# A change to a kernel

A Trainium2 kernel in Tile for eight cores. Each change is traced through the code before it is run; then its result is given, and at the end why.

## The inputs

From the reference program:

~~~python
D_MODEL = 1024
BATCH = 1
SEQ = 1024
DEPTH = 2
N_A = max(1, DEPTH // 2)
N_B = DEPTH - N_A
D_CONV = D_MODEL
CONV_K = 3
N_HEADS = 16
HEAD_DIM = D_MODEL // N_HEADS
D_ATTN = N_HEADS * HEAD_DIM
Q_BLOCK = 128
EPS = 1e-6
kernel_name = "yoco_shortconv_stickbreaking_adaln"
_drawn_inputs = setup_float32
def setup_float32(seed: int = 0) -> dict:
    key = jax.random.key(0)
    ks = jax.random.split(key, 20)
    D = D_MODEL
    nrm = lambda k, shape, s: jax.random.normal(k, shape, jnp.float32) * s
    return {
        "x": nrm(ks[0], (BATCH, SEQ, D), 1.0),
        "c": nrm(ks[1], (BATCH, D), 1.0),
        "a_mod_w": nrm(ks[2], (N_A, D, 3 * D), 0.02),
        "a_mod_b": nrm(ks[3], (N_A, 3 * D), 0.01),
        "a_norm_g": 1.0 + nrm(ks[4], (N_A, D), 0.02),
        "a_w_in": nrm(ks[5], (N_A, D, 4 * D_CONV), D ** -0.5),
        "a_conv_w": nrm(ks[6], (N_A, CONV_K, D_CONV), CONV_K ** -0.5),
        "a_w_out": nrm(ks[7], (N_A, D_CONV, D), D_CONV ** -0.5),
        "kv_mod_w": nrm(ks[8], (D, 2 * D), 0.02),
        "kv_mod_b": nrm(ks[9], (2 * D,), 0.01),
        "kv_norm_g": 1.0 + nrm(ks[10], (D,), 0.02),
        "w_kv": nrm(ks[11], (D, 2 * D_ATTN), D ** -0.5),
        "b_mod_w": nrm(ks[12], (N_B, D, 3 * D), 0.02),
        "b_mod_b": nrm(ks[13], (N_B, 3 * D), 0.01),
        "b_norm_g": 1.0 + nrm(ks[14], (N_B, D), 0.02),
        "b_w_qz": nrm(ks[15], (N_B, D, 2 * D_ATTN), D ** -0.5),
        "b_w_out": nrm(ks[16], (N_B, D_ATTN, D), D_ATTN ** -0.5),
        "final_norm_g": 1.0 + nrm(ks[17], (D,), 0.02),
    }
def setup_float32(seed=0):
    import zlib
    import numpy as np
    out = dict(_drawn_inputs(seed))
    spreads = {}
    factors = {'a_mod_b': 3.91,
     'a_norm_g': 3.72,
     'kv_mod_b': 8.0,
     'kv_norm_g': 8.0,
     'b_mod_b': 8.0,
     'b_norm_g': 8.0,
     'final_norm_g': 2.885}
    for name, (base, spread) in spreads.items():
        noise = np.random.default_rng([zlib.crc32(name.encode()), seed]).standard_normal(out[name].shape)
        drawn = base * np.exp(spread * noise) if base else spread * noise
        out[name] = __import__('jax').numpy.asarray(drawn.astype(out[name].dtype))
    for name, factor in factors.items():
        out[name] = (out[name] * factor).astype(out[name].dtype)
    return out
def setup_inputs():
    return {k: jnp.asarray(v).astype(jnp.bfloat16) for k, v in setup_float32(0).items()}
~~~

## The kernel

This version passes the check below. Parts that the changes do not touch are left out, as marked.

~~~python
from concourse import mybir, bass
AF = mybir.ActivationFunctionType
OP = mybir.AluOpType
AX = mybir.AxisListType
bf = mybir.dt.bfloat16
f16 = mybir.dt.float16
f32 = mybir.dt.float32
RG = [list(range(8))]
EPS = 1e-6
def input_shard_spec():
    ax = ("core_a", "core_b", "hbm")
    return {
# ... lines 13 to 19 left out
def kernel(tc, ins, outs):
    nc = tc.nc
    ins = {k: t[tuple(slice(None) for _ in t.shape)] for k, t in ins.items()}
    PS = bass.MemoryType.PSUM
    with (
        tc.tile_pool(name="sb", bufs=1) as sb,
        tc.tile_pool(name="wk", bufs=2) as wk,
        tc.tile_pool(name="pbig", bufs=2, space=PS) as pbig,
        tc.tile_pool(name="pt", bufs=2, space=PS) as pt,
        tc.tile_pool(name="pm", bufs=1, space=PS) as pmm,
        tc.manual_schedule(),
    ):
# ... lines 32 to 34 left out
        def bulk(dst, src, depth=3):
            d = nc.sync.dma_start(out=dst, in_=src)
            if len(queue) >= depth:
                tc.add_manual_dep(
                    d.ins, queue[-depth].ins.name,
                    mybir.DependencyInfo(mybir.DependencyClass.Sync, mybir.DependencyReason.DATA),
                    reason="bounds the transfers in flight",
                )
            queue.append(d)
            return d
# ... lines 45 to 48 left out
        warm0 = sb.tile([1, 1], f32, name="warm0")
        nc.vector.memset(warm0[:], 0.0)
# ... lines 51 to 53 left out
        nc.scalar.activation(warm0[:], warm0[:], AF.Silu)
        vecs = sb.tile([16, 128], bf, name="vecs")
        vecs2 = sb.tile([16, 128], bf, name="vecs2")
        nc.scalar.dma_start(out=vecs[0:8, :], in_=rows8(ins["c"][0]))
        bmoda = sb.tile([1, 384], bf, name="bmoda")
        nc.scalar.dma_start(out=bmoda[:], in_=ins["a_mod_b"])
        nc.scalar.dma_start(out=vecs[8:16, :], in_=rows8(ins["a_norm_g"][0]))
        wam = sb.tile([128, 8, 384], bf, name="wam", tag="s6")
        amw = kxn(ins["a_mod_w"][0])
        for k0, k1 in ((0, 3), (3, 6), (6, 8)):
            bulk(wam[:, k0:k1], amw[:, k0:k1])
        pid = nc.sync.partition_id()
        hh = (pid >> 2).with_bounds(min_val=0, max_val=1)
        g4 = (pid & 3).with_bounds(min_val=0, max_val=3)
        xtt = sb.tile([128, 4, 1024], bf, name="xtt", tag="s8x")
        xh = sb.tile([4, 1024], bf, name="xh")
        def load_x(s, j):
            bulk(xtt[:, 2 * s + j, :], x[bass.ds(hh * 256 + (512 * s + 128 * j), 128), :])
        wins = [sb.tile([128, 8, 2, 256], bf, name=f"win{i}", tag=("s8a", "s8b")[i]) for i in range(2)]
        winv = ins["a_w_in"][0].rearrange("(a p) (g c) -> p a g c", p=128, g=4)
        def load_win(i, j):
            src = (2, 1, 3, 0)[2 * i + j]
            for k0 in (0, 4):
                bulk(wins[i][:, k0:k0 + 4, j], winv[:, k0:k0 + 4, src, bass.ds(g4 * 256, 256)])
        load_x(0, 0)
        load_x(0, 1)
        load_win(0, 0)
        load_win(0, 1)
        load_x(1, 0)
        load_x(1, 1)
        nc.sync.dma_start(out=xh[0:2, :], in_=x[bass.ds(hh * 254, 2), :])
        nc.sync.dma_start(out=xh[2:4, :], in_=x[bass.ds(hh * 256 + 510, 2), :])
        cwr = sb.tile([3, 256], bf, name="cwr")
        nc.sync.dma_start(out=cwr[:], in_=ins["a_conv_w"][0][:, bass.ds(g4 * 256, 256)])
        load_win(1, 0)
        load_win(1, 1)
        wkm = sb.tile([128, 8, 640], bf, name="wkm")
        kmw = kxn(ins["kv_mod_w"])
        bmw = kxn(ins["b_mod_w"][0])
        nc.sync.dma_start(out=vecs2[0:8, :], in_=rows8(ins["kv_norm_g"]))
        nc.sync.dma_start(out=vecs2[8:16, :], in_=rows8(ins["b_norm_g"][0]))
# ... lines 95 to 104 stand in the diff
        wao = sb.tile([128, 8, 1024], bf, name="wao", tag="s16")
        aow = kxn(ins["a_w_out"][0])
        for o in range(4):
            for k0 in (0, 4):
                bulk(wao[:, k0:k0 + 4, o * 256:(o + 1) * 256], aow[:, k0:k0 + 4, o * 256:(o + 1) * 256])
# ... lines 110 to 118 stand in the diff
            nc.sync.dma_start(
                out=gfin[c * 32:(c + 1) * 32, :],
                in_=ins["final_norm_g"][c * 256:(c + 1) * 256].unsqueeze(0).broadcast_to([32, 256]),
            )
        ident = sb.tile([128, 128], bf, name="ident")
        nc.gpsimd.memset(ident[:], 0.0)
        nc.gpsimd.affine_select(
            out=ident[:], in_=ident[:], compare_op=OP.not_equal, fill=1.0, base=0,
            pattern=[[-1, 128]], channel_multiplier=1,
        )
        identh = sb.tile([128, 128], f16, name="identh")
        nc.gpsimd.tensor_copy(identh[:], ident[:])
        mneg = sb.tile([128, 128], bf, name="mneg")
        nc.gpsimd.memset(mneg[:], 0.0)
        nc.gpsimd.affine_select(
            out=mneg[:], in_=mneg[:], compare_op=OP.is_ge, fill=-1e30, base=-1,
            pattern=[[-1, 128]], channel_multiplier=1,
        )
        mhalf = sb.tile([128, 1], f32, name="mhalf")
        nc.gpsimd.memset(mhalf[:], -0.5)
        ones = sb.tile([128, 128], f32, name="ones")
        nc.gpsimd.memset(ones[:], 1.0)
        onesq = sb.tile([128, 128], bf, name="onesq")
        nc.gpsimd.memset(onesq[:], 1.0)
        onesb = sb.tile([128, 2], bf, name="onesb")
        nc.gpsimd.memset(onesb[:, 0:1], 1.0)
        nc.gpsimd.memset(onesb[:, 1:2], 0.0)
        zero1 = sb.tile([128, 1], f32, name="zero1")
        nc.gpsimd.memset(zero1[:], 0.0)
        quad = sb.tile([128, 4, 32], f32, name="quad")
        nc.gpsimd.tensor_tensor(quad[:, 0], ident[:, 0:32], ident[:, 32:64], OP.add)
        nc.gpsimd.tensor_tensor(quad[:, 1], ident[:, 64:96], ident[:, 96:128], OP.add)
        nc.gpsimd.tensor_tensor(quad[:, 0], quad[:, 0], quad[:, 1], OP.add)
        for c in range(1, 4):
            nc.gpsimd.tensor_copy(quad[:, c], quad[:, 0])
        def keep_warm(n):
            ps = pmm.tile([128, 512], f32, name="mm")
            for _ in range(n):
                nc.tensor.matmul(ps[:], ident[:], idle[:], start=True, stop=True)
        flags = sb.tile([128, 8], f32, name="flags")
        nc.gpsimd.memset(flags[:, 0:4], 0.0)
        nc.gpsimd.memset(flags[:, 4:8], 1.0)
        def rstd_of(ssq, n, name):
            ms = wk.tile([n, 1], f32, name=f"ms{name}")
            nc.vector.tensor_scalar(ms[:], ssq, 1.0 / 1024, EPS, op0=OP.mult, op1=OP.add)
            r = wk.tile([n, 1], f32, name=f"r{name}")
            nc.gpsimd.tensor_tensor(r[:], ms[:], mhalf[0:n, :], OP.pow)
            return r
        def hilo(src, shape, name):
            hl = sb.tile([*shape, 2], bf, name=name)
            nc.vector.tensor_copy(hl[..., 0], src)
            nc.vector.tensor_tensor(hl[..., 1], src, hl[..., 0], OP.subtract)
            return hl
        def interleave(*gens):
            gens = list(gens)
            while gens:
                gens = [g for g in gens if next(g, g) is not g]
        def opened(dsts):
            cm = tc.collective(replica_groups=RG, shared_outs=dsts, sems=len(dsts))
            cc = cm.__enter__()
            left = [len(dsts)]
            def sender(k):
                def send(src, **pattern):
                    inc = cc.remote_dma_broadcast_einops(dsts[k], src, remote_sem=cc.sems[k], **pattern)
                    cc.wait_inc(cc.sems[k], inc, acquire=[dsts[k]])
                    left[0] -= 1
                    if not left[0]:
                        cm.__exit__(None, None, None)
                return send
            return [sender(k) for k in range(len(dsts))]
# ... lines 189 to 196 stand in the diff
        SCATTER = dict(rearrange="R p S f -> S p R f")
        vc = sb.tile([128, 38], f32, name="vc")
        fl = sb.tile([128, 1], f32, name="fl")
        nc.vector.tensor_copy(fl[:], flags[:, bass.ds(vid, 1)])
        keep_warm(5)
        pv = pt.tile([128, 64], bf, name="t")
        nc.tensor.transpose(pv[:, 0:8], vecs[0:8, :], ident[0:8, 0:8])
        sc = sb.tile([128, 8], f32, name="sc")
        nc.scalar.activation(sc[:], pv[:, 0:8], AF.Silu)
        sc2 = hilo(sc[:], [128, 8], "sc2")
        keep_warm(3)
        def modulate(w, nblk, bias, name, send):
            ps = pt.tile([128, nblk, 2], f32, name="t")
            for j in range(nblk):
                for k in range(8):
                    nc.tensor.matmul(ps[:, j, :], w[:, k, j * 128:(j + 1) * 128], sc2[:, k, :], start=(k == 0), stop=False)
# ... lines 213 to 222 stand in the diff
        gatea = moda[:, 16:24]
        hT = sb.tile([128, 8, 516], bf, name="hT", tag="s8h")
        def normed(rows, n):
            junk = wk.tile([n, 1024], bf, name="junk")
            ssq = wk.tile([n, 1], f32, name="ssqx")
            nc.scalar.activation(junk[:], rows, AF.Square, accum_out=ssq[:])
            r = wk.tile([n, 1], f32, name="rx")
            nc.gpsimd.tensor_scalar(r[:], ssq[:], 1024 * EPS, None, op0=OP.add)
            nc.gpsimd.tensor_tensor(r[:], r[:], mhalf[0:n, :], OP.pow)
            xn = wk.tile([n, 1024], bf, name="xn")
            nc.vector.tensor_scalar(xn[:], rows, r[:], 32.0, op0=OP.mult, op1=OP.mult)
            return xn
        def modulated(dst, src, k):
            if k < 4:
                nc.scalar.activation(dst, src, AF.Identity, scale=gsa[:, k:k + 1], bias=sha[:, k:k + 1])
            else:
                nc.vector.tensor_scalar(dst, src, gsa[:, k:k + 1], sha[:, k:k + 1], op0=OP.mult, op1=OP.add)
        def transposed_x(p, xn):
# ... lines 241 to 256 stand in the diff
            ph = pmm.tile([128, 2, 2, 4], f32, name="po")
            for j in range(2):
                for cb in range(2):
                    for k in range(8):
                        nc.tensor.matmul(
                            ph[:, j, cb, :], wins[0][:, k, j, cb * 128:cb * 128 + 128], hT[:, k, 0:4],
                            start=(k == 0), stop=(k == 7),
                        )
            uh = sb.tile([128, 2, 4], f32, name="uh")
            nc.vector.tensor_copy(uh[:], ph[:, 0])
            ch = sb.tile([128, 2, 4], f32, name="ch")
# ... lines 268 to 282 stand in the diff
            nc.scalar.copy(u[:], p1[:, 0])
            nc.vector.tensor_tensor(
                cu[:, s, :, 2:258], p1[:, 1].rearrange("p (a b) -> p a b", a=2), u[:].rearrange("p (a b) -> p a b", a=2), OP.mult
# ... lines 286 to 298 stand in the diff
            yr = yrs[s]
            for o in range(4):
                for k in range(8):
                    nc.tensor.matmul(
                        px[:, o, :], wao[:, k, (half * 4 + o) * 128:(half * 4 + o + 1) * 128],
                        yr[:].rearrange("p (a g) c t -> p g c a t", a=2)[:, k // 2, k % 2], start=(k == 0), stop=(k == 7)
                    )
        sqs = [sb.tile([128, 8, 64], bf, name=f"sq{s}") for s in range(2)]
        def residual(px, s, half):
            o = slice(half * 4, half * 4 + 4)
            x1 = x1T[s]
            for j in range(4):
                k = half * 4 + j
                nc.vector.scalar_tensor_tensor(
                    x1[:, k], px[:, j], gatea[:, k:k + 1], xoT[:, k, s * 64:(s + 1) * 64], OP.mult, OP.add
# ... lines 314 to 327 stand in the diff
        def send_x(s, prb, send):
            xn1 = wk.tile([128, 8, 64], bf, name="xn1", tag="k1")
            last_xn1[0] = nc.vector.tensor_tensor(xn1[:], x1T[s][:], prb[:].unsqueeze(1).broadcast_to([128, 8, 64]), OP.mult)
            send(xn1[:].rearrange("p k t -> p (k t)"), **GATHER)
        keep_warm(5)
        p0a = pt.tile([128, 4, 256], bf, name="t")
        p0b = pt.tile([128, 4, 256], bf, name="t")
        xn0 = normed(xtt[:, 0, :], 128)
        xn1 = normed(xtt[:, 1, :], 128)
        pv2 = pmm.tile([128, 64], bf, name="po")
        nc.tensor.transpose(pv2[:, 0:16], vecs[0:16, :], ident[0:16, 0:16])
        nc.vector.tensor_copy(vc[:, 8:16], pv2[:, 8:16])
        for j, xn in ((0, xn0), (1, xn1)):
            for k in (4, 0, 5, 1, 6, 2, 7, 3):
                p = p0a if k < 4 else p0b
                nc.tensor.transpose(p[:, k % 4, j * 128:j * 128 + 128], xn[:, k * 128:(k + 1) * 128], ident[:])
        keep_warm(3)
        nc.vector.scalar_tensor_tensor(gsa[:], moda[:, 8:16], 1.0, vc[:, 8:16], OP.add, OP.mult)
        for k in range(8):
            modulated(hT[:, k, 4:260], (p0a if k < 4 else p0b)[:, k % 4, :], k)
        xn2 = normed(xtt[:, 2, :], 128)
        xn3 = normed(xtt[:, 3, :], 128)
        xnh = normed(xh[:], 4)
        p1 = pbig.tile([128, 2, 512], f32, name="big")
        proj_a(p1, 0, (0, 1), 0)
        gated_c(0, p1)
        p2 = pt.tile([128, 8, 128], bf, name="t")
        transposed_x(p2, xn2)
        p3 = pt.tile([128, 8, 128], bf, name="t")
        transposed_x(p3, xn3)
        ph = pmm.tile([128, 8, 4], bf, name="po")
        for k in range(8):
            nc.tensor.transpose(ph[:, k, :], xnh[:, k * 128:(k + 1) * 128], ident[0:4, 0:4])
        hh1 = sb.tile([128, 8, 4], f32, name="hh1")
        nc.vector.tensor_tensor(hh1[:], ph[:], gsa[:].unsqueeze(2).broadcast_to([128, 8, 4]), OP.mult)
        nc.vector.tensor_tensor(hT[:, :, 0:4], hh1[:], sha.unsqueeze(2).broadcast_to([128, 8, 4]), OP.add)
        pv3 = pmm.tile([128, 64], bf, name="mm")
# ... lines 365 to 372 stand in the diff
                if j == 0:
# ... lines 374 to 398 stand in the diff
        nc.scalar.copy(xoT[:], po[:])
# ... lines 400 to 413 stand in the diff
                scale = (gsb if g < 2 else gsk)[:, k:k + 1]
                if eng is nc.scalar:
# ... lines 416 to 425 stand in the diff
                tc.add_manual_dep(
                    d.ins, after.ins.name,
                    mybir.DependencyInfo(mybir.DependencyClass.Sync, mybir.DependencyReason.DATA),
# ... lines 429 to 473 stand in the diff
                if nfold[0] < 16:
                    k, c = nfold[0] // 2, nfold[0] % 2
# ... lines 476 to 483 stand in the diff
        nc.gpsimd.memset(vT[:, 0:1], 0.0)
        dvT = sb.tile([128, 1024], f16, name="dvT")
        dv = sb.tile([128, 8, 128], f16, name="dv")
        zs = sb.tile([128, 1024], f32, name="zs")
        ps_z, sgz = {}, {}
        def project(ps, h, g):
            cols = slice(h * 512, h * 512 + 512)
            for k in range(8):
                if k == 4:
                    yield
                rhs = xall[h][:, :, k, :].rearrange("p r (a t) -> p a r t", a=2)
                nc.tensor.matmul(ps[:], wpf[:, g, k, :], rhs, start=(k == 0), stop=(k == 7))
            bias = b2[:, g:g + 1]
            if g == 0:
                nc.scalar.activation(qT[:, cols], ps[:], AF.Identity, bias=bias)
            elif g == 2:
                nc.scalar.activation(kT[:, cols], ps[:], AF.Identity, bias=bias)
            elif g == 3:
                c0 = h * 512
                nc.scalar.activation(vT[:, c0 + 1:c0 + 513], ps[:], AF.Identity, bias=bias)
            else:
                ps_z[h], sgz[h] = ps, wk.tile([128, 512], f32, name="sgz", tag="u")
                nc.scalar.activation(sgz[h][:], ps[:], AF.Sigmoid, bias=bias)
        def turn_v(h):
            c0 = h * 512
            p = pt.tile([128, 4, 128], f16, name="t")
            for j in range(4):
                nc.tensor.transpose(p[:, j, :], dvT[:, c0 + j * 128:c0 + (j + 1) * 128], identh[:])
            nc.scalar.copy(dv[:, h * 4:h * 4 + 4, :], p[:])
        sbuf = [sb.tile([128, 2, 1024], f32, name=f"sbuf{i}", tag=("s8a", "s8b")[i]) for i in range(2)]
        Pt = sb.tile([128, 3, 2, 1024], f16, name="Pt", tag="s8x")
        aTb = sb.tile([128, 2, 2, 8, 128], f16, name="aTb", tag="s8h")
        falls = sb.tile([128, 4, 8, 256], bf, name="falls", tag="s16")
        gTs = [sb.tile([128, 8, 32], bf, name=f"gT{h}") for h in range(4)]
        grs = [sb.tile([128, 8, 32], bf, name=f"gr{h}") for h in range(4)]
        ORDER = (3, 2, 5, 4, 7, 6, 1, 0)
        def weigh(i):
            u = ORDER.index(i)
            n = 128 * (i + 1)
            zt = [pbig.tile([128, 1024], f32, name="big") for _ in range(2)]
            for c0 in range(0, n, 512):
# ... lines 525 to 527 left out
                    rows = slice(e * 64, e * 64 + 64)
                    nc.tensor.matmul(zt[e][:, c0:c1], qT[rows, i * 128:(i + 1) * 128], kT[rows, c0:c1], start=True, stop=not last)
                if last:
                    for e in range(2):
                        nc.tensor.matmul(zt[e][:, n - 128:n], ident[:], mneg[:], start=False, stop=True)
            for e in range(2):
                nc.scalar.activation(sbuf[u % 2][:, e, 0:n], zt[e][:, 0:n], AF.Sigmoid, scale=-0.125)
        def stick(i, e):
            u = ORDER.index(i)
            n = 128 * (i + 1)
            P, s = Pt[:, u % 3, e, 0:n], sbuf[u % 2][:, e, 0:n]
            nc.vector.tensor_tensor_scan(P[:, ::-1], s[:, ::-1], zero1[:].broadcast_to([128, n]), 1.0, OP.mult, OP.add)
            nc.gpsimd.affine_select(
                out=P[:, n - 128:n], in_=P[:, n - 128:n], compare_op=OP.is_ge, fill=0.0, base=-1,
                pattern=[[-1, 128]], channel_multiplier=1,
            )
        def turn(i):
            u = ORDER.index(i)
            for e in range(2):
                P = Pt[:, u % 3, e, :]
                p = pt.tile([128, 8, 128], f16, name="t")
                for j in range(i + 1):
                    nc.tensor.transpose(p[:, j, :], P[:, j * 128:(j + 1) * 128], identh[:])
                nc.scalar.copy(aTb[:, u % 2, e, 0:i + 1, :], p[:, 0:i + 1, :])
        def apply(i):
            u = ORDER.index(i)
            po = pmm.tile([128, 128], f32, name="po")
            nc.tensor.matmul(po[:], identh[:], vT[:, i * 128:(i + 1) * 128], start=True, stop=False)
            for j in range(i + 1):
                for e in range(2):
                    rows = slice(e * 64, e * 64 + 64)
                    nc.tensor.matmul(po[rows, :], dv[:, j, rows], aTb[:, u % 2, e, j, :], start=False, stop=(j == i))
            pos[i] = po
        pos = {}
        def gate(i):
            po = pos.pop(i)
            S0 = (i % 2) * 4
            nc.vector.tensor_tensor(
# ... lines 566 to 572 stand in the diff
            fall = falls[:, n]
            ps = (pbig if slot == "big" else pmm).tile([128, 256], f32, name=slot)
            for k in range(8):
                for c in range(4):
                    nc.tensor.matmul(
                        ps[c * 32:c * 32 + 32, :], gr[:, k, :], wbo[:, k, c * 256:c * 256 + 256], start=(k == 0), stop=False,
                        tile_position=(0, c * 32),
                    )
            for j in range(2):
                for q in range(2):
                    for c in range(4):
                        nc.tensor.matmul(
                            ps[c * 32:c * 32 + 32, j * 128:(j + 1) * 128], x1hl[s][:, c * 2 + j, a * 32:a * 32 + 32, q], ident[:],
                            start=False, stop=(j == 1 and q == 1), tile_position=(0, c * 32),
                        )
            junk = wk.tile([128, 256], bf, name="junk2", tag="junk")
            ssq = wk.tile([128, 1], f32, name="ssqf")
            nc.scalar.activation(junk[:], ps[:], AF.Square, accum_out=ssq[:])
            yield
            pss = pt.tile([128, 1], f32, name="t")
            nc.tensor.matmul(pss[:], quad[:].rearrange("p a b -> p (a b)"), ssq[:], start=True, stop=True)
            r = rstd_of(pss[:], 128, "f")
            yield
            fin = wk.tile([128, 256], bf, name="fin")
            nc.vector.scalar_tensor_tensor(fin[:], ps[:], r[:], gfin[:], OP.mult, OP.mult)
            senders[4 + n](fin[:], **GATHER)
            ov = out.rearrange("(n r t) f -> n t r f", n=4, r=8)
            for c in range(4):
                (nc.scalar if n == 0 and c % 2 else nc.sync).dma_start(
# ... lines 602 to 607 stand in the diff
                key = arg[0:2]
# ... lines 609 to 614 stand in the diff
            elif op == "S":
                nc.vector.scalar_tensor_tensor(zs[:, i * 512:i * 512 + 512], ps_z[i][:], b2[:, 1:2], sgz[i][:], OP.add, OP.mult)
            elif op == "V":
                turn_v(i)
            elif op == "Z":
                weigh(i)
            elif op == "C":
                stick(i, int(arg[1]))
            elif op == "T":
                turn(i)
            elif op == "A":
                apply(i)
            elif op == "g":
                gate(i)
            elif op == "X":
                senders[i](gTs[i][:], **SCATTER)
            elif op == "F":
                if i not in parts:
                    parts[i] = finish(i, arg[2:])
                next(parts[i], None)
            elif op == "K":
# ... lines 636 to 645 stand in the diff
~~~

## The check

Each version is built for the chip and then run in the instruction-level simulator with its race detector on. The run must end, and the outputs must be finite and agree with the reference within bounds. A version can fail by a data race, a semaphore race, a deadlock, NaN or inf, wrong values, a read of memory that it has not written, or a refusal by the build. The simulator fills memory that was never written with NaN and refuses most reads of bytes that still belong to an earlier tile. Tile gives a tile its slot at its first write; tiles of one tag take their slots in the order in which the code first writes them, while other ready work may be reordered; a deadlock over slots is found when the kernel is built. The race detector takes semaphore waits and drains, with what follows from them, as order. Queue order serves between TensorE's matmuls and transposes, except in the row-tile case below; on another engine it does not order a compute instruction's write after an earlier compute instruction's read, whatever the distance. It also counts as data races, when nothing orders them, two engines on one PSUM bank and 32-partition quadrant, reads included; two matmuls from different row tiles of one tiling mode into one bank and quadrant; and two Pool instructions in which different Q7 cores both read or both write the same 16 partitions, the cores being counted from each operand's start partition. A wait on an engine's compute instruction covers its earlier compute instructions. Most reads of SBUF or PSUM bytes last written under another tensor's name are refused, padding included.

## Change 1, to the kernel above

~~~diff
--- before.py
+++ after.py
@@ -95,10 +95,6 @@
         bmodb = sb.tile([1, 640], bf, name="bmodb")
         nc.sync.dma_start(out=bmodb[:, 0:256], in_=ins["kv_mod_b"].unsqueeze(0))
         nc.sync.dma_start(out=bmodb[:, 256:640], in_=ins["b_mod_b"])
-        for k0 in (0, 4):
-            bulk(wkm[:, k0:k0 + 4, 0:256], kmw[:, k0:k0 + 4])
-        for k0, k1 in ((0, 3), (3, 6), (6, 8)):
-            bulk(wkm[:, k0:k1, 256:640], bmw[:, k0:k1])
         xo = sb.tile([128, 1024], bf, name="xo")
         for s in range(4):
             nc.sync.dma_start(out=xo[32 * s:32 * s + 32, :], in_=x[bass.ds(pid * 32 + 256 * s, 32), :])
@@ -110,9 +106,14 @@
         wp = sb.tile([128, 8, 4, 128], bf, name="wp")
         wqv = ins["b_w_qz"][0].rearrange("(a p) (g c) -> p a g c", p=128, g=2)
         wkv = ins["w_kv"].rearrange("(a p) (g c) -> p a g c", p=128, g=2)
+        for k0 in (0, 4):
+            bulk(wkm[:, k0:k0 + 4, 0:256], kmw[:, k0:k0 + 4])
+        for k0, k1 in ((0, 3), (3, 6), (6, 8)):
+            bulk(wkm[:, k0:k1, 256:640], bmw[:, k0:k1])
         for g in (2, 0, 3, 1):
             v = wqv[:, :, g] if g < 2 else wkv[:, :, g - 2]
-            bulk(wp[:, :, g], v[:, :, bass.ds(pid * 128, 128)])
+            for k0 in (0, 4):
+                bulk(wp[:, k0:k0 + 4, g], v[:, k0:k0 + 4, bass.ds(pid * 128, 128)])
         wbo = sb.tile([128, 8, 1024], bf, name="wbo")
         gfin = sb.tile([128, 256], bf, name="gfin")
         for c in range(4):
@@ -189,8 +190,8 @@
         yrs = [sb.tile([128, 8, 2, 32], bf, name=f"yr{h}") for h in range(2)]
         xall = [sb.tile([128, 8, 8, 64], bf, name=f"xall{h}") for h in range(2)]
         modall = [sb.tile([128, 8, n], f32, name=f"modall{n}") for n in (3, 5)]
-        send_mod1, send_y0, send_mod2, send_y1, send_x0, send_x1 = opened(
-            [modall[0][:], yrs[0][:].rearrange("p r c t -> p r (c t)"), modall[1][:], yrs[1][:].rearrange("p r c t -> p r (c t)")]
+        send_mod1, send_mod2, send_y0, send_y1, send_x0, send_x1 = opened(
+            [t[:] for t in modall] + [t[:].rearrange("p r c t -> p r (c t)") for t in yrs]
             + [t[:].rearrange("p r k t -> p r (k t)") for t in xall]
         )
         GATHER = dict(repeat="R p f -> S p R f")
@@ -213,10 +214,12 @@
                 nc.tensor.matmul(
                     ps[:, j, :], bias[0:1, j * 128:(j + 1) * 128], onesb[0:1, :], start=False, stop=True
                 )
+                yield
             m = sb.tile([128, nblk], f32, name=name)
             nc.vector.tensor_reduce(m[:], ps[:], axis=AX.X, op=OP.add)
             send(m[:], **GATHER)
-        modulate(wam, 3, bmoda, "moda", send_mod1)
+        for _ in modulate(wam, 3, bmoda, "moda", send_mod1):
+            pass
         moda = modall[0][:].rearrange("p r j -> p (r j)")
         gsa = sb.tile([128, 8], f32, name="gsa")
         sha = moda[:, 0:8]
@@ -241,16 +244,15 @@
             for k in range(8):
                 nc.tensor.transpose(p[:, k], xn[:, k * 128:(k + 1) * 128], ident[:])
         xoT = sb.tile([128, 8, 128], bf, name="xoT")
-        cwd = sb.tile([128, 6, 128], bf, name="cwd")
         cu = sb.tile([128, 2, 2, 258], bf, name="cu")
         x1T = [sb.tile([128, 8, 64], f32, name=f"x1T{h}") for h in range(2)]
         x1hl = []
-        def proj_a(ps, i, js, s):
-            for cb in range(2):
+        def proj_a(ps, i, js, s, cbs=(0, 1)):
+            for cb in cbs:
                 for n, k in enumerate((4, 0, 5, 1, 6, 2, 7, 3)):
-                    for j in js:
+                    for j in ((js,) if isinstance(js, int) else js):
                         nc.tensor.matmul(
-                            ps[:, j, cb * 256:cb * 256 + 256], wins[i][:, k, j, cb * 128:cb * 128 + 128],
+                            ps[:, cb * 256:cb * 256 + 256] if isinstance(js, int) else ps[:, j, cb * 256:cb * 256 + 256], wins[i][:, k, j, cb * 128:cb * 128 + 128],
                             hT[:, k, 4 + s * 256:260 + s * 256], start=(n == 0), stop=(n == 7),
                         )
         def halo():
@@ -268,15 +270,17 @@
             nc.vector.tensor_tensor(ch[:], ph[:, 1], uh[:], OP.mult)
             nc.vector.tensor_scalar(cu[:, 0, :, 0:2], ch[:, :, 0:2], fl[:], None, op0=OP.mult)
             nc.vector.tensor_copy(cu[:, 1, :, 0:2], ch[:, :, 2:4])
-        def conv(s, sz):
-            pc = pmm.tile([128, 512], f32, name=("mm", "po")[s])
+        cvs = [sb.tile([128, 2, 256], f32, name=f"cv{s}") for s in range(2)]
+        def conv(s, j):
             for cb in range(2):
-                for j in range(3):
-                    nc.tensor.matmul(
-                        pc[:, cb * 256:cb * 256 + 256], cwd[:, 2 * j + cb], cu[:, s, cb, j:j + 256], start=(j == 0), stop=(j == 2)
-                    )
+                w, src, acc = vc[:, 32 + 2 * j + cb:33 + 2 * j + cb], cu[:, s, cb, j:j + 256], cvs[s][:, cb]
+                if j == 2:
+                    nc.vector.tensor_scalar(acc, src, w, None, op0=OP.mult)
+                else:
+                    nc.vector.scalar_tensor_tensor(acc, src, w, acc, OP.mult, OP.add)
+        def gated_z(s, sz):
             csz = wk.tile([128, 512], f32, name="csz")
-            nc.vector.tensor_tensor(csz[:], pc[:], sz[:], OP.mult)
+            nc.vector.tensor_tensor(csz[:], cvs[s][:].rearrange("p a b -> p (a b)"), sz[:], OP.mult)
             return csz
         def gated_c(s, p1):
             u = wk.tile([128, 512], f32, name="u")
@@ -286,13 +290,13 @@
             )
         def silu_z(p2):
             sz = wk.tile([128, 512], f32, name="sz")
-            nc.scalar.activation(sz[:], p2[:, 0], AF.Silu)
+            nc.scalar.activation(sz[:], p2[:], AF.Silu)
             return sz
         last_y = [None]
         def send_y(s, p2, csz, send):
             y = wk.tile([128, 8, 2, 32], bf, name="y", tag="k1")
             last_y[0] = nc.vector.tensor_tensor(
-                y[:], p2[:, 1].rearrange("p (c S t) -> p S c t", c=2, S=8), csz[:].rearrange("p (c S t) -> p S c t", c=2, S=8), OP.mult
+                y[:], p2[:].rearrange("p (c S t) -> p S c t", c=2, S=8), csz[:].rearrange("p (c S t) -> p S c t", c=2, S=8), OP.mult
             )
             send(y[:].rearrange("p r c t -> p r (c t)"), **SCATTER)
         def out_a(px, s, half):
@@ -314,14 +318,14 @@
                 )
             nc.scalar.activation(sqs[s][:, o], x1[:, o], AF.Square)
         def rstd_1(s):
-            pss = pbig.tile([64, 1], f32, name="big")
+            pss = pt.tile([64, 1], f32, name="t")
             for k in range(8):
                 nc.tensor.matmul(pss[:], sqs[s][:, k, :], onesb[:, 0:1], start=(k == 0), stop=(k == 7))
             return rstd_of(pss[:], 64, "1")
         def spread(r):
             dg = wk.tile([64, 64], f32, name="dg")
             nc.vector.tensor_scalar(dg[:], ident[0:64, 0:64], r[:], None, op0=OP.mult)
-            prb = pbig.tile([128, 64], f32, name="big")
+            prb = pt.tile([128, 64], f32, name="t")
             nc.tensor.matmul(prb[:], ones[0:64, :], dg[:], start=True, stop=True)
             return prb
         last_xn1 = [None]
@@ -365,8 +369,8 @@
         for cb in range(2):
             nc.tensor.transpose(pv3[:, cb * 4:cb * 4 + 3], cwr[:, cb * 128:(cb + 1) * 128], ident[0:3, 0:3])
         nc.vector.tensor_copy(vc[:, 32:38].rearrange("p (j c) -> p c j", c=2), pv3[:, 0:8].rearrange("p (c j) -> p c j", c=2)[:, :, 0:3])
-        pz = pbig.tile([128, 2, 512], f32, name="big")
-        proj_a(pz, 1, (0,), 0)
+        pz = pbig.tile([128, 512], f32, name="big")
+        proj_a(pz, 1, 0, 0)
         for j, p in ((0, p2), (1, p3)):
             for k in range(8):
                 dst, src = hT[:, k, 260 + 128 * j:388 + 128 * j], p[:, k, :]
@@ -374,25 +378,17 @@
                     nc.scalar.activation(dst, src, AF.Identity, scale=gsa[:, k:k + 1], bias=sha[:, k:k + 1])
                 else:
                     nc.vector.tensor_scalar(dst, src, gsa[:, k:k + 1], sha[:, k:k + 1], op0=OP.mult, op1=OP.add)
-        for j in range(6):
-            nc.vector.tensor_scalar(cwd[:, j], ident[:], vc[:, 32 + j:33 + j], None, op0=OP.mult)
         sz0 = silu_z(pz)
+        conv(0, 2)
         halo()
-        proj_a(pz, 1, (1,), 0)
-        csz = conv(0, sz0)
-        send_y(0, pz, csz, send_y0)
+        conv(0, 1)
+        conv(0, 0)
+        pb = pmm.tile([128, 512], f32, name="mm")
+        proj_a(pb, 1, 1, 0)
+        csz = gated_z(0, sz0)
+        send_y(0, pb, csz, send_y0)
         p1 = pbig.tile([128, 2, 512], f32, name="big")
-        proj_a(p1, 0, (0, 1), 1)
-        gated_c(1, p1)
-        modulate(wkm, 5, bmodb, "mod2", send_mod2)
-        mod2 = modall[1]
-        mkv = sb.tile([128, 16], f32, name="mkv")
-        mb = sb.tile([128, 24], f32, name="mb")
-        gsk = sb.tile([128, 8], f32, name="gsk")
-        gsb = sb.tile([128, 8], f32, name="gsb")
-        pz = pbig.tile([128, 2, 512], f32, name="big")
-        proj_a(pz, 1, (0,), 1)
-        sz1 = silu_z(pz)
+        proj_a(p1, 0, (0, 1), 1, (0,))
         po = pt.tile([128, 8, 128], bf, name="t")
         for k in range(8):
             nc.tensor.transpose(po[:, k, :], xo[:, k * 128:(k + 1) * 128], ident[:])
@@ -400,14 +396,39 @@
         pv4 = pt.tile([128, 64], bf, name="t")
         nc.tensor.transpose(pv4[:, 0:16], vecs2[:], ident[0:16, 0:16])
         nc.vector.tensor_copy(vc[:, 16:32], pv4[:, 0:16])
-        csz = conv(1, sz1)
-        proj_a(pz, 1, (1,), 1)
+        px0 = [pmm.tile([128, 4, 64], f32, name=n) for n in ("mm", "po")]
+        out_a(px0[0], 0, 0)
+        residual(px0[0], 0, 0)
+        out_a(px0[1], 0, 1)
+        residual(px0[1], 0, 1)
+        proj_a(p1, 0, (0, 1), 1, (1,))
+        r0 = rstd_1(0)
+        gated_c(1, p1)
+        mods = modulate(wkm, 5, bmodb, "mod2", send_mod2)
+        for _ in range(3):
+            next(mods)
+        prb0 = spread(r0)
+        conv(1, 2)
+        send_x(0, prb0, send_x0)
+        for _ in mods:
+            pass
+        conv(1, 1)
+        conv(1, 0)
+        pz = pbig.tile([128, 512], f32, name="big")
+        proj_a(pz, 1, 0, 1)
+        sz1 = silu_z(pz)
+        nc.scalar.activation(warm0[:], warm0[:], AF.Sigmoid)
+        mod2 = modall[1]
+        mkv = sb.tile([128, 16], f32, name="mkv")
+        mb = sb.tile([128, 24], f32, name="mb")
+        gsk = sb.tile([128, 8], f32, name="gsk")
+        gsb = sb.tile([128, 8], f32, name="gsb")
         nc.vector.tensor_copy(mkv[:].rearrange("p (r j) -> p r j", j=2), mod2[:, :, 0:2])
         nc.vector.tensor_copy(mb[:].rearrange("p (r j) -> p r j", j=3), mod2[:, :, 2:5])
         nc.vector.scalar_tensor_tensor(gsk[:], mkv[:, 8:16], 1.0, vc[:, 16:24], OP.add, OP.mult)
         nc.vector.scalar_tensor_tensor(gsb[:], mb[:, 8:16], 1.0, vc[:, 24:32], OP.add, OP.mult)
-        send_y(1, pz, csz, send_y1)
-        nc.scalar.activation(warm0[:], warm0[:], AF.Sigmoid)
+        pb = pmm.tile([128, 512], f32, name="mm")
+        proj_a(pb, 1, 1, 1)
         wpf = sb.tile([128, 4, 8, 128], bf, name="wpf")
         def fold_p(eng, g, k0, k1):
             for k in range(k0, k1):
@@ -416,10 +437,18 @@
                     eng.mul(wpf[:, g, k], wp[:, k, g], scale)
                 else:
                     eng.tensor_scalar(wpf[:, g, k], wp[:, k, g], scale, None, op0=OP.mult)
+        fold_p(nc.vector, 2, 0, 4)
+        csz = gated_z(1, sz1)
+        fold_p(nc.vector, 2, 4, 8)
+        shk = hilo(mkv[:, 0:8], [128, 8], "shk")
+        shb = hilo(mb[:, 0:8], [128, 8], "shb")
+        send_y(1, pb, csz, send_y1)
         dgk = sb.tile([128, 8, 128], bf, name="dgk")
-        for k in range(8):
-            nc.gpsimd.tensor_scalar(dgk[:, k], ident[:], mb[:, 16 + k:17 + k], None, op0=OP.mult)
+        def gate_diagonals(k0, k1):
+            for k in range(k0, k1):
+                nc.vector.tensor_scalar(dgk[:, k], ident[:], mb[:, 16 + k:17 + k], None, op0=OP.mult)
         grow = sb.tile([128, 1024], bf, name="grow")
+        b2 = sb.tile([128, 4], f32, name="b2")
         def load_wbo(k0, k1, after):
             for k in range(k0, k1):
                 d = nc.sync.dma_start(out=wbo[:, k], in_=ins["b_w_out"][0][k * 128:(k + 1) * 128, :])
@@ -429,45 +458,19 @@
                     reason="keeps the exchange first",
                 )
         load_wbo(0, 4, last_y[0])
-        px = [[pmm.tile([128, 4, 64], f32, name=n) for n in ("mm", "po")], [pt.tile([128, 4, 64], f32, name="t") for _ in range(2)]]
-        out_a(px[0][0], 0, 0)
-        residual(px[0][0], 0, 0)
-        fold_p(nc.scalar, 2, 0, 6)
-        out_a(px[0][1], 0, 1)
-        residual(px[0][1], 0, 1)
-        keep_warm(1)
-        r0 = rstd_1(0)
-        shk = hilo(mkv[:, 0:8], [128, 8], "shk")
-        shb = hilo(mb[:, 0:8], [128, 8], "shb")
-        fold_p(nc.scalar, 2, 6, 8)
-        fold_p(nc.scalar, 0, 0, 5)
-        out_a(px[1][0], 1, 0)
-        prb0 = spread(r0)
-        out_a(px[1][1], 1, 1)
-        send_x(0, prb0, send_x0)
-        residual(px[1][0], 1, 0)
-        residual(px[1][1], 1, 1)
-        pg = pbig.tile([128, 8, 128], f32, name="big")
-        for k in range(8):
-            nc.tensor.matmul(pg[:, k, :], onesq[:], dgk[:, k], start=True, stop=True)
-        r1 = rstd_1(1)
-        nc.scalar.copy(grow[:, 0:512], pg[:, 0:4].rearrange("p a b -> p (a b)"))
-        nc.scalar.copy(grow[:, 512:1024], pg[:, 4:8].rearrange("p a b -> p (a b)"))
-        fold_p(nc.vector, 0, 5, 7)
-        prb1 = spread(r1)
-        pb2 = pbig.tile([128, 4, 2], f32, name="big")
-        b2 = sb.tile([128, 4], f32, name="b2")
-        for g in (2, 0, 3, 1):
+        def shifted(gs):
+            pb2 = pbig.tile([128, 4, 2], f32, name="big")
+            for g in gs:
+                for k in range(8):
+                    nc.tensor.matmul(pb2[:, g, :], wp[:, k, g, :], (shb if g < 2 else shk)[:, k, :], start=(k == 0), stop=(k == 7))
+            for g in gs:
+                nc.vector.tensor_reduce(b2[:, g:g + 1], pb2[:, g:g + 1, :], axis=AX.X, op=OP.add)
+        def gate_rows():
+            pg = pbig.tile([128, 8, 128], f32, name="big")
             for k in range(8):
-                nc.tensor.matmul(pb2[:, g, :], wp[:, k, g, :], (shb if g < 2 else shk)[:, k, :], start=(k == 0), stop=(k == 7))
-        send_x(1, prb1, send_x1)
-        load_wbo(4, 8, last_xn1[0])
-        nc.vector.tensor_reduce(b2[:], pb2[:], axis=AX.X, op=OP.add)
-        fold_p(nc.vector, 0, 7, 8)
-        fold_p(nc.scalar, 3, 0, 4)
-        fold_p(nc.vector, 3, 4, 8)
-        fold_p(nc.vector, 1, 0, 8)
-        keep_warm(2)
+                nc.tensor.matmul(pg[:, k, :], onesq[:], dgk[:, k], start=True, stop=True)
+            nc.scalar.copy(grow[:, 0:512], pg[:, 0:4].rearrange("p a b -> p (a b)"))
+            nc.scalar.copy(grow[:, 512:1024], pg[:, 4:8].rearrange("p a b -> p (a b)"))
         nfold = [0]
         def fold(eng, n):
             for _ in range(n):
@@ -476,8 +479,6 @@
                     nfold[0] += 1
                     w = wbo[:, k, c * 512:(c + 1) * 512]
                     eng.tensor_tensor(w, w, grow[:, c * 512:(c + 1) * 512], OP.mult)
-        for s in range(2):
-            x1hl.append(hilo(x1T[s][:], [128, 8, 64], f"x1hl{s}"))
         qkv = sb.tile([128, 2, 1024], bf, name="qkv")
         qT, kT = qkv[:, 0, :], qkv[:, 1, :]
         vT = sb.tile([128, 1025], f16, name="vT")
@@ -566,7 +567,7 @@
                 gTs[i // 2][:, S0:S0 + 4, :], po[:].rearrange("p (S t) -> p S t", t=32),
                 zs[:, i * 128:(i + 1) * 128].rearrange("p (S t) -> p S t", t=32), OP.mult,
             )
-        senders = opened([g[:] for g in grs] + [falls[:, n] for n in range(4)])
+        senders = []
         def finish(n, slot):
             s, a = n // 2, n % 2
             gr = grs[n]
@@ -602,6 +603,7 @@
                     out=ov[n, :, :, c * 256:(c + 1) * 256], in_=fall[c * 32:c * 32 + 32],
                 )
         parts = {}
+        px1 = []
         def step(op, arg):
             i = int(arg[0]) if arg else 0
             if op == "P":
@@ -609,6 +611,27 @@
                 if key not in parts:
                     parts[key] = project(pmm.tile([128, 512], f32, name=arg[3:]), i, int(arg[1]))
                 next(parts[key], None)
+            elif op == "B":
+                shifted([int(c) for c in arg])
+            elif op == "w":
+                fold_p(nc.scalar if arg[3] == "a" else nc.vector, i, int(arg[1]), int(arg[2]))
+            elif op == "O":
+                if i == 0:
+                    px1[:] = [pt.tile([128, 4, 64], f32, name="t") for _ in range(2)]
+                out_a(px1[i], 1, i)
+                residual(px1[i], 1, i)
+            elif op == "R":
+                px1.append(rstd_1(1))
+            elif op == "Q":
+                send_x(1, spread(px1.pop()), send_x1)
+                load_wbo(4, 8, last_xn1[0])
+                senders.extend(opened([g[:] for g in grs] + [falls[:, n] for n in range(4)]))
+            elif op == "h":
+                x1hl.append(hilo(x1T[i][:], [128, 8, 64], f"x1hl{i}"))
+            elif op == "d":
+                gate_diagonals(i * 4, i * 4 + 4)
+            elif op == "E":
+                gate_rows()
             elif op == "D":
                 c0 = i * 512
                 nc.vector.tensor_tensor(dvT[:, c0:c0 + 512], vT[:, c0:c0 + 512], vT[:, c0 + 1:c0 + 513], OP.subtract)
@@ -636,10 +659,10 @@
                 keep_warm(i)
             elif op == "G":
                 fold(nc.gpsimd, 1)
-        plan = """P02amm P00apo G P02bmm P00bpo P12amm G G G Z3 G G C31 G P12bmm G C30 P10apo Z2 G P10bpo P03amm Z5
-            P03bmm C20 C21 C50 P13apo C51 D0 T2 Z4 P01amm T3 P13bpo G V0 C41 P01bmm C40 D1 Z7 A3 S0 g3 G G T5
-            P11amm A2 C70 Z6 G V1 g2 C71 P11bmm T4 X1 A5 G G Z1 S1 T7 g5 C60 A4 C61 g4 G F10mm X2 T6 C11 C10 A7
-            F11mm g7 F12mm Z0 C00 T1 A6 g6 F20big C01 A1 T0 X3 g1 A0 g0 X0 F21big F30mm F00big F22big F31mm
-            F01big F32mm F02big"""
+        plan = """B2 w004d w048a P02amm P02bmm B0 O0 P00apo O1 P00bpo R h0 w304d w348a d0 d1 Q P03amm E B31 P03bmm
+            w108d P01apo P01bpo Z3 C31 C30 Z2 D0 S0 G G C20 C21 V0 T3 h1 P12amm P12bmm A3 P10amm T2 g3 P10bmm Z5
+            A2 C50 g2 C51 P13amm P13bmm  X1 Z4 D1 V1 P11amm P11bmm C41 T5 C40 S1 Z7 A5 C70 g5 G G G Z6 C71 T4 A4
+            G G Z1 g4 T7 C60 C61 A7 G G G G G G G G G X2 F10mm T6 C11 C10 F11mm g7 F12mm Z0 C00 T1 A6 g6 F20big
+            C01 A1 T0 X3 g1 A0 g0 X0 F21big F30mm F00big F22big F31mm F01big F32mm F02big"""
         for st in plan.split():
             step(st[0], st[1:])
~~~

### Trace

1. Hunks in order.
   - wkm loads move after wao; wp loads split into k halves.
   - The `opened` list is reordered, with its names.
   - `modulate` becomes a generator.
   - `cwd` goes; `proj_a` takes an int `js` and `cbs`.
   - `conv` becomes DVE taps into new `cvs`; `gated_z` is added.
   - `silu_z`/`send_y` take one-bank tiles.
   - `rstd_1`/`spread` move from tag "big" to "t".
   - The layer-A tail is rewritten: px0 in "mm"/"po", x0 sent before mod2.
   - `shifted`, `gate_rows` and `gate_diagonals` are added; the second `opened` moves into step Q.
   - New ops B, w, O, R, Q, h, d, E and a new plan.

2. Loads. `bulk` makes each transfer wait on the one three before it in `queue`, always an earlier one, so no cycle. wkm columns 0:256 and 256:640 are covered for k 0..7 before `modulate(wkm, ...)`. wp halves k0=0,4 cover 8 rows for each g. Complete.

3. Collective order. Names `send_mod1, send_mod2, send_y0, send_y1, send_x0, send_x1` meet list modall[0], modall[1], yrs[0], yrs[1], xall[0], xall[1]: each matches. Sends occur mod1, y0, x0, mod2, y1, x1. Could list order matter? Each sender waits on its own `cc.sems[k]`, and `left` counts 6 to 0 whatever the order. The exit is at x1, inside Q, and the second `opened` follows it in the same branch, so the two do not nest. All cores run the same order, so even a queue that blocked on each wait would find its peers' matching send earlier in theirs.

4. Second group. `falls` shares tag "s16" with wao. The last wao reads are O0 and O1, both before Q, so the slot passes after them. `senders = []` is extended before X1, and `finish` reads the same list object.

5. Generator. For nblk=5, three `next` calls run j=0,1,2; the `for` runs j=3,4, then reduce and send. Does a later `start` lose earlier columns of the bank? The Trainium skill's PSUM page says first_mm clears bits, not data, and every earlier j had finished. `prb0` is written between j=2 and j=3: is it in another bank? Tag "t" first writes are po, pv4, pss, ps(mod2), prb0, on two slots: ps(mod2) holds one, so prb0 takes the other, which pss had, and needs only pss read by `rstd_of`, which is earlier. No cycle.

6. conv. `conv(0, 2)` writes `acc` with tensor_scalar, then j=1 and j=0 accumulate. w = vc column 32+2j+cb, the same index as `cwd[:, 2 * j + cb]`. Tap 2 reads cu 2:258, written by `gated_c(0)`; taps 1 and 0 read 1:257 and 0:256, and `halo()` has written columns 0:2 first. For s=1, `gated_c(1, p1)` precedes `conv(1, 2)` and halo has written `cu[:, 1, :, 0:2]`. vc 32:38 is written before the first tap. All operands are SBUF from partition 0, scalar [128,1] fp32; `acc` as in1 and out is elementwise in place. Legal and initialised.

7. proj_a. With `js` 0 the output is `ps[:, 0:256]`, then 256:512, in one bank, groups in sequence. pz takes source j=0 (silu), pb takes j=1, as the two halves of the old pz did. p1 at s=1: cb=0 fills both j banks, then cb=1 later restarts; data of cb=0 stays.

8. Slots "mm"/"po". mm: pv3, pb, px0[0], pb, P02. po: ph, px0[1], P00. px0[0] waits on `send_y(0, pb, ...)`, earlier on DVE. The second pb waits on `residual(px0[0])`, P02 on `send_y(1, ...)`, which precedes B2. Tag "big": p1, pz, p1, pz, pb2(2), pb2(0), pg, pb2(31), zt. pz's second use needs only sz0; pb2(2) needs `gated_c(1)`, done. No tile waits on a later reader.

9. Residual inputs. xoT is copied by ACT before `residual(px0[0], 0, 0)`; x1T[0] and sqs[0] are complete before `rstd_1(0)`. DVE order is rstd's ms, gated_c, dg, conv, send_x; PE's prb0 waits on dg alone. Acyclic.

10. Plan, first part. g=2 is folded by vector 0:4, 4:8 and b2[:,2] comes from B2 before P02b's bias. w004d and w048a cover g=0; B0 precedes P00b. w304d/w348a cover g=3 before P03a; B31 sits between P03a and P03b, and the bias is used only in the second half after `yield`. w108d covers g=1 before P01. R appends to px1 after O0 and O1, and Q pops that r tile; px1[0], px1[1] are addressed before the append. shk and shb exist before B2. d0 and d1 fill dgk before E; E fills grow before the first G.

11. Plan, attention. Does sbuf[u%2] get overwritten early? Z5 (slot 0) comes after C31 C30; Z4 after C20 C21; Z7 after C50 C51; Z6 after C41 C40; Z1 after C70 C71; Z0 after C60 C61. Pt slots: C41/C40 use 0 after T3; C70 uses 1 after T2; C60 uses 2 after T5; C11 uses 0 after T4; C00 uses 1 after T7. aTb: T5 after A3, T4 after A2, T7 after A5, T6 after A4, T1 after A7, T0 after A6. "po": P01 is held until S0, then A3 g3 A2 g2 A5 g5 A4 g4 A7 g7 A6 g6 A1 g1 A0 g0 alternate. "mm": P11 is held until S1, and F10mm comes later.

12. Readers in the middle. Z5 needs q and k of half 1: P10 and P12 finish before it. V1 follows D1, which follows P13b. g5 follows S1. X1 follows g3 and g2; X2 follows g5 and g4; X3 follows g7, g6; X0 follows g1, g0.

13. Folds and finish. G counts: 2 after S0, 3 before Z6, 2 before Z1, 9 before X2: 16, which is k 0..7 by two halves, all before F10. wbo 4..7 is loaded in Q. h0 then h1 append in order, before any F. Each n has F0, F1, F2.

14. Race view of moved work. dgk moves from Pool to DVE, removing Pool accesses. b2 columns are written by separate reduces of only written PSUM columns `pb2[:, g:g+1, :]`. k1 buffers rotate y0, xn1, y1, xn1; y1 reuses y0's slot after its send, which the tile dependency covers.

15. cvs adds 4096 bytes and cwd frees 1536; the printed tiles sum to roughly 196,000 bytes against about 208 KiB, so not near. PSUM tags remain 4+2+2 banks.

16. Weighing: no fault found. The riskiest new access is prb0 in tag "t" while the half-done mod2 accumulator sits in the other slot; `return rstd_of(pss[:], 64, "1")` closes it by reading pss earlier. The next is the Q-step reopening over wao's slot, closed by O1 before Q. Left-out lines (for example around `vid` and `idle`) are untouched. Forecast: it should pass.

Verdict before the run: it passes the check (chance of passing: 83 in 100).

### Result

The version passed the check.

## Why change 1 passed

A near version read memory that it had not written, or went out of bounds:

~~~text
concourse.bass_interp.WorkerFailure: Worker process crashed during simulation: 1 (exit code 1), 2 (exit code 1), 3 (exit code 1), 4 (exit code 1), 5 (exit code 1), 6 (exit code 1), 7 (exit code 1), 8 (exit code 1)
Worker 1 raised RuntimeError: Attempt to read data for sbuf tensor b2_831 (id: 100) accessed memory that's uninitialized
(The other workers' errors are in this exception's `raised`, and on stderr.)
~~~

From that version to this one (the hunks that bear on the fault; 12 others are left out):

~~~diff
--- before.py
+++ after.py
@@ -458,4 +464,5 @@
                 for k in range(8):
                     nc.tensor.matmul(pb2[:, g, :], wp[:, k, g, :], (shb if g < 2 else shk)[:, k, :], start=(k == 0), stop=(k == 7))
+            for g in gs:
                 nc.vector.tensor_reduce(b2[:, g:g + 1], pb2[:, g:g + 1, :], axis=AX.X, op=OP.add)
         def gate_rows():
@@ -651,9 +660,9 @@
             elif op == "G":
                 fold(nc.gpsimd, 1)
-        plan = """B20 P02amm P02bmm O0 O1 P00apo R P00bpo h0 w304d w348a Q P03amm E P03bmm w108d P01apo P01bpo B31 Z3
-            C31 C30 Z2 D0 V0 S0 G G C20 T3 C21 h1 K2 P12amm P12bmm A3 P10amm T2 g3 P10bmm Z5 A2 C50 g2 C51
-            P13amm P13bmm  X1 Z4 D1 V1 P11amm P11bmm C41 T5 C40 S1 Z7 A5 C70 g5 G G G Z6 C71 T4 A4 G G Z1 g4 T7
-            X2 C60 C61 A7 G G G G G G G F10mm T6 C11 C10 F11mm g7 F12mm Z0 C00 T1 A6 g6 F20big C01 A1 T0 X3 g1
-            A0 g0 X0 F21big F30mm F00big F22big F31mm F01big F32mm F02big"""
+        plan = """B2 w004d w048a P02amm P02bmm B0 O0 P00apo O1 P00bpo R h0 w304d w348a d0 d1 Q P03amm E B31 P03bmm
+            w108d P01apo P01bpo Z3 C31 C30 Z2 D0 S0 G G C20 C21 V0 T3 h1 P12amm P12bmm A3 P10amm T2 g3 P10bmm Z5
+            A2 C50 g2 C51 P13amm P13bmm  X1 Z4 D1 V1 P11amm P11bmm C41 T5 C40 S1 Z7 A5 C70 g5 G G G Z6 C71 T4 A4
+            G G Z1 g4 T7 C60 C61 A7 G G G G G G G G G X2 F10mm T6 C11 C10 F11mm g7 F12mm Z0 C00 T1 A6 g6 F20big
+            C01 A1 T0 X3 g1 A0 g0 X0 F21big F30mm F00big F22big F31mm F01big F32mm F02big"""
         for st in plan.split():
             step(st[0], st[1:])
~~~

The place where the near version broke is the bias `b2`, now written column by column by `shifted` wherever the plan puts a B op. `project` reads `bias = b2[:, g:g+1]` in an activation after its eighth matmul, in the second P op of each pair. The deciding rule comes from the code and the simulator's message: a column must be written, in code order, before the first bias that reads it.

In this version `B2` precedes `P02bmm`, `B0` precedes `P00bpo`, and `P03amm E B31 P03bmm` writes columns 3 and 1 before `P03bmm` and `P01bpo`. Every reader then follows its writer, including `S0`, which reads `b2[:, 1:2]`.

The near version's plan ran `P03amm E P03bmm w108d P01apo P01bpo B31`. Nothing had written column 3 when `P03bmm` read it, nor column 1 when `P01bpo` did. Its message names tensor `b2_831` as uninitialized. It does not name the reading instruction; `P03bmm`'s activation is the likely one, being first in code order. Tile can order a read only after a writer already traced, so a later `B31` could not help. The tile is allocated once and has no other writer.

On a chip. No chip run of this version is shown, and a pass in the simulator leaves that open.

The trace in hindsight. Step 10 decided it: "B31 sits between P03a and P03b, and the bias is used only in the second half after `yield`" is the exact protection the near version lacks. Step 16 ranked prb0 and the reopening in Q as riskiest instead, not `b2`.

Step 8 is false in "po: ph, px0[1], P00": `halo()` allocates a second "po" tile, so from ph on the order is ph, halo's ph, px0[1], P00. The added tile is read by `uh` and `ch` before px0[1], so no cycle follows.

Step 3 is also false in "Each sender waits on its own `cc.sems[k]`". `cc.wait_inc` only declares that the count will come and holds no engine; this core's later reads and writes of the acquired `dsts[k]` wait for it. Its conclusion, that the list order does not matter, still holds.

Recounted and right: 16 G ops (2+3+2+9), all sbuf, Pt and aTb slots, 4096 and 1536 bytes. The pass settles slot deadlock and space for this version. Steps 15 and 16 left unprinted lines uncounted.

To carry over. When a small tensor's one write is split by column and scheduled from a plan string, list for each column its writer op and its first reader op, and check that the writer comes first in the plan.
